# A change to a kernel

A Trainium2 kernel in raw Bass. Each change is traced through the code before it is run; then its result is given, and at the end why.

## The inputs

From the reference program:

~~~python
D_MODEL = 1024
BATCH = 1
SEQ = 256
DEPTH = 1
CHUNK = 64
D_CONV = 512
CONV_WIDTH = 31
N_HEADS = 8
HEAD_DIM = 64
D_ATTN = N_HEADS * HEAD_DIM
D_MIX = D_CONV + D_ATTN
Q_BLOCK = 128
D_FF = 2816
EPS = 1e-6
N_IN = 2 * D_CONV + 3 * D_ATTN + N_HEADS
DEPTH_2 = 2
PLE_DIM = 256
N_A_LAYERS = DEPTH_2 // 2
N_B_LAYERS = DEPTH_2 - N_A_LAYERS
GDN_HEADS = 8
GDN_HEAD_DIM = 128
GDN_WIDTH = GDN_HEADS * GDN_HEAD_DIM
CONV_WIDTH_2 = 4
GDN_CHUNK = 64
SB_HEADS = 8
SB_HEAD_DIM = 128
SB_WIDTH = SB_HEADS * SB_HEAD_DIM
SB_BLOCK = 128
FFN_HIDDEN = -(-8 * D_MODEL // (3 * 256)) * 256
_drawn_inputs = setup_inputs
def setup_inputs(seed=0):
    out = dict(first_inputs(seed))
    for name, value in second_inputs(seed + 1).items():
        if name != "x":
            out[name + "_2"] = value
    return out
def setup_inputs(seed=0):
    import zlib
    import numpy as np
    out = dict(_drawn_inputs(seed))
    spreads = {}
    factors = {'conv_ln_b': 4.036,
     'ffn2_norm': 3.006,
     'ln_mix_2': 3.091,
     'ln_ffn_2': 3.456,
     'ln_ple_2': 8.0,
     'gdn_norm_2': 5.851,
     'kv_norm_2': 5.529,
     'k_norm_2': 8.0,
     'sb_q_norm_2': 8.0}
    for name, (base, spread) in spreads.items():
        noise = np.random.default_rng([zlib.crc32(name.encode()), seed]).standard_normal(out[name].shape)
        drawn = base * np.exp(spread * noise) if base else spread * noise
        out[name] = __import__('jax').numpy.asarray(drawn.astype(out[name].dtype))
    for name, factor in factors.items():
        out[name] = (out[name] * factor).astype(out[name].dtype)
    return out
~~~

## The kernel

This version passes the check below. Parts that the changes do not touch are left out, as marked.

~~~python
from contextlib import ExitStack
import math
import concourse.bass as bass
from concourse import mybir
F32 = mybir.dt.float32
F32R = mybir.dt.float32r
I32 = mybir.dt.int32
ALU = mybir.AluOpType
ACT = mybir.ActivationFunctionType
AX_X = mybir.AxisListType.X
P = 128
EPS = 1e-6
BIG = 1e30
SIGN = -(1 << 31)
def build_program(nc, a, out):
# ... lines 16 to 32 left out
    RAW, SPLIT = 4, 4
# ... lines 34 to 37 left out
    slots, first = [], {}
    BESIDE = NBLK - 2
    def stream_gate_up(name, w, ple=None):
        first[name] = len(slots)
# ... lines 42 to 48 left out
        first[name] = len(slots)
# ... lines 50 to 54 left out
        first[name] = len(slots)
# ... lines 56 to 60 left out
        first[name] = len(slots)
# ... lines 62 to 64 left out
    SEVEN = (1, 2, 4, 5)
    def stream_down(name, w):
        first[name] = len(slots)
        v = w.rearrange("(k p) n -> p k n", p=P)
        for s in range(KF // 2):
            slots.append([(("rows", 2), v[:, 2 * s:2 * s + 2, :])])
            if s in SEVEN:
# ... lines 72 to 96 left out
    wide_slots = {n: KF // 2 + len(SEVEN) if n[:4] == "down" else KD // 2 for n in WIDE}
    pair_at = {s + sum(x < s for x in SEVEN): s for s in range(KF // 2)}
    seven_at = {s + sum(x < s for x in SEVEN): m for m, s in enumerate(SEVEN)}
    SEVEN_SLOTS = [first[f"down{f}"] + i for f in range(4) for i in sorted(seven_at)]
    COMBINED = [w + 1 for w in SEVEN_SLOTS]
# ... lines 102 to 110 left out
    with ExitStack() as ctx:
# ... lines 112 to 129 left out
        bank = [ctx.enter_context(nc.psum_tensor(f"bank{i}", [P, 512], F32)) for i in range(8)]
# ... lines 131 to 257 left out
        G_, GL, ROWA, ROWQ, COL, CKS, CQS, CVN, BETA, TMP = range(10)
        raw_in = [sem(f"raw_in{i}") for i in range(RAW)]
        w_hi, w_half, w_lo, w_used = sem("w_hi"), sem("w_half"), sem("w_lo"), sem("w_used")
# ... lines 261 to 296 left out
        def last_group(name):
            return first[name] + wide_slots[name] - SPLIT
# ... lines 299 to 303 left out
        def _(sp):
            def load_consts():
                done = sem("consts_in")
                sp.dma_start(row_tap[TAPS * CT:, :], a["conv_b"][0].rearrange("(c p) -> c p", p=P)).then_inc(done, 16)
                sp.dma_start(row_tap[0:TAPS * CT, :], a["conv_w"][0].rearrange("k (c p) -> (k c) p", p=P)).then_inc(done, 16)
                sp.dma_start(row_tap4[:], a["gdn_conv_2"][0].rearrange("k (c p) -> (k c) p", p=P)).then_inc(done, 16)
                sp.dma_start(attn_gain[:], a["out_norm_attn"][0].partition_broadcast(P)).then_inc(done, 16)
                sp.dma_start(forget_b[:], a["forget_b"][0].partition_broadcast(P)).then_inc(done, 16)
                sp.dma_start(a_log[:], a["gdn_a_log_2"][0].partition_broadcast(P)).then_inc(done, 16)
                sp.dma_start(dt_bias[:], a["gdn_dt_bias_2"][0].partition_broadcast(P)).then_inc(done, 16)
                sp.dma_start(head_gain[:, GDNG, :], a["gdn_norm_2"][0].partition_broadcast(P)).then_inc(done, 16)
                sp.dma_start(head_gain[:, KG, :], a["k_norm_2"].partition_broadcast(P)).then_inc(done, 16)
                sp.dma_start(head_gain[:, QG, :], a["sb_q_norm_2"][0].partition_broadcast(P)).then_inc(done, 16)
                sp.dma_start(narrow[:, :, 0:H1], a["w_in"][0].rearrange("(k p) n -> p k n", p=P)[:, :, 5 * 512:])\
                    .then_inc(done, 16)
                sp.dma_start(narrow[:, :, H1:H1 + 2 * H2],
                             a["gdn_w_in_2"][0].rearrange("(k p) n -> p k n", p=P)[:, :, 8 * 512:]).then_inc(done, 16)
            for w, pieces in enumerate(slots):
# ... lines 322 to 340 left out
                if w == first["mix"] + 8:
                    sp.wait_ge(w_used, first["mix"])
# ... lines 343 to 373 left out
        def wait_wide(eng, m, t, b):
# ... lines 375 to 378 left out
            else:
                eng.wait_ge(w_used, first[WIDE[m]] + wide_slots[WIDE[m]])
        @block.scalar
        def _(act):
            split_to = [FIRST]
            steps = [0]
            def step(ins):
                steps[0] += 1
                ins.then_inc(sem("act_step"), 1)
                act.wait_ge(sem("act_step"), steps[0])
            def split(n):
                while split_to[0] < min(n, NSLOT):
                    w = split_to[0]
                    act.wait_ge(raw_in[w % RAW], arrived[w])
                    if w in COMBINED:
                        act.wait_ge(sem("seven_w"), COMBINED.index(w) + 1)
                    if w >= SPLIT:
                        act.wait_ge(w_used, w - SPLIT + 1)
                    c = slice(512 if w in SEVEN_SLOTS else 0, SLOT)
                    act.activation(whi[w % SPLIT][:, c], raw[w % RAW][:, c], ACT.Copy).then_inc(w_hi, 1)
                    split_to[0] += 1
            def norm_sum(n, t, ready, value):
# ... lines 401 to 404 left out
                    act.wait_ge(sem("turn_T"), 4 * (i - 1) + 2 * t + 2)
                if n == FINAL + 1:
                    act.wait_ge(sem("norm_ss"), nth(FINAL, t))
                if n == FINAL and t:
                    act.wait_ge(sem("norm_ss"), nth(FINAL + 1, t - 1))
                spare = hnat[:].rearrange("p a b c -> p (a b c)")
                junk = spare if n in (FINAL, FINAL + 1) else xs[:, t, :]
                if whole:
                    act.activation(junk, (xs if n == FINAL + 1 else X)[:, t, :], ACT.Square,
                                   accum_out=sumsq[:, 2 * n + t, 0:1]).then_inc(sem("norm_ss"), 1)
                    return
                for b in range(2):
                    c = slice(b * 512, (b + 1) * 512)
                    if b:
                        act.wait_ge(ready, value)
                    ins = act.activation(junk[:, c], X[:, t, c], ACT.Square, scale=1.0 / ROOT_D, accum_out=sumsq[:, 2 * n + t, b:b + 1])
                ins.then_inc(sem("norm_ss"), 1)
            def turn_hi(name, t, dst=None, halves=range(2)):
                dst = dst or xThi
                for b in halves:
                    act.wait_ge(sem("turn_T"), 4 * turn(name) + 2 * t + b + 1)
                    act.activation(dst[:, 4 * b:4 * b + 4, t * P:(t + 1) * P],
                                   bank[4 + b][:].rearrange("p (k c) -> p k c", k=4),
                                   ACT.Copy).then_inc(sem("turn_hi"), 1)
            def norm(n, m, follows, dst=None, before=None):
                if n == 2:
                    split(first[follows] + 2)
                for t in range(NT):
                    if before:
                        before(t)
                    if n == FINAL + 1:
                        norm_sum(n, t, sem("final_g"), t + 1)
                    elif n != 8:
                        norm_sum(n, t, sem("x_ready"), added(m, t))
                    if follows:
                        split(first[follows] + (ahead(follows) if t else 2))
                    turn_hi(f"n{n}", t, dst)
                    if t == 0 and follows:
                        split(first[follows] + min(ahead(follows), 3))
            def ffn(f):
                def hidden_hi(j):
                    n = block_of(f, j)
                    act.wait_ge(*read(n))
                    act.activation(hidden_tiles(hThi, j), hraw[:, n % 2].rearrange("p b (m q) -> p m b q", m=4),
                                   ACT.Copy).then_inc(sem("ffn_hi"), 1)
                for j in range(NBLK):
                    s = up_slot(f, j)
                    beside = f >= 2 and j == BESIDE
                    if f >= 2 and j == BESIDE - 2:
                        act.wait_ge(sem("p_T"), f - 1)
                        act.activation(pThi[:].rearrange("p k t -> p (k t)"), bank[6][:], ACT.Copy).then_inc(sem("p_hi"), 1)
                    if beside:
                        e = first[f"ple_p{f - 2}"]
                        split(e + SPLIT)
                        for t in range(NT):
                            act.wait_ge(*((sem("pp_mm0"), f - 1) if t == 0 else (w_used, e + 1)))
                            for h in range(2):
                                ins = act.activation(pp[:, t, h * 512:(h + 1) * 512], bank[6 + h][:], ACT.Copy)
                            ins.then_inc(sem("pp_in"), 1)
                            if t == 0:
                                hidden_hi(j - 2)
                    split(s + (0 if j == 0 else 1) + SPLIT)
                    for t in range(NT):
                        if t == 0:
                            act.wait_ge(sem("ffn_mm0"), NBLK * f + j + 1)
                        else:
                            split(s + 1 + SPLIT)
                            act.wait_ge(w_used, s + 2)
                        if f or j >= 2:
                            act.wait_ge(sem("ffn_blk"), NBLK * f + j - 1)
                        act.activation(hnat[:, j % 2, t, :], bank[2 * (j % 2) + t][:, 0:256],
                                       ACT.Silu).then_inc(sem("ffn_silu"), 1)
                    split(s + 2 + SPLIT)
                    if j >= 2 and not beside:
                        hidden_hi(j - 2)
                    if f == 0 and j == 4:
                        act.wait_ge(sem("consts_in"), 16 * N_LOADS)
                        act.activation(narrow_m[:, :, 0, :], narrow[:, :, 0:H1], ACT.Copy)
                        act.activation(narrow_g[:, :, 0, :], narrow[:, :, H1:], ACT.Copy).then_inc(did("narrow_hi"), 1)
                def sums_hi(m):
# ... lines 485 to 496 stand in the diff
                s = first["mix"]
                split(s + 1 + SPLIT)
                act.wait_ge(w_used, s + 2)
                for t in range(NT):
                    ins = act.activation(a_nat[:, t, :], bank[t][:], ACT.Copy)
                ins.then_inc(did("m_a"), 1)
                act.wait_ge(*once("m_flx"))
                act.activation(flT[:], bank[6][0:2 * H1, 0:SEQ], ACT.Copy).then_inc(did("m_flT"), 1)
                act.preload_act_table(ACT.Sigmoid)
                def gate(m):
                    return act.activation(gs[:, 2 * m:2 * m + 2, :].rearrange("p c t -> p (c t)"), bank[1 + 2 * m][:], ACT.Sigmoid)
                act.wait_ge(*once("m_aT"))
                gate(0).then_inc(did("m_sig0"), 1)
                split(s + 2 + SPLIT)
                split(s + 3 + SPLIT)
                act.wait_ge(w_used, s + 4)
                gate(1).then_inc(did("m_sig1"), 1)
                split(s + 4 + SPLIT)
                act.wait_ge(*once("m_z"))
                step(act.activation(zfe[:], zfe[:], ACT.Exp))
                act.activation(zfe[:], zfe[:], ACT.Ln, bias=1.0).then_inc(did("m_ln"), 1)
                split(s + 6 + SPLIT)
                act.wait_ge(*once("m_minus"))
                for i in range(2):
                    for r in range(2):
                        rows = slice(r * D1, (r + 1) * D1)
                        ins = act.activation(qz[rows, 4 * i + r:4 * i + r + 3:2, :],
                                             bank[4 + i][rows, :].rearrange("p (c t) -> p c t", c=2), ACT.Copy, scale=D1 ** -0.5)
                ins.then_inc(did("m_q"), 1)
                act.wait_ge(*once("m_cum"))
                z6 = bank[6][:, 288:288 + NT * H1].rearrange("p (t j r) -> p t j r", t=NT, r=2)
                act.activation(cumx[:, :, :, 0], z6[:, :, :, 1], ACT.Copy)
                act.activation(cumx[:, :, :, D1], z6[:, :, :, 0], ACT.Copy).then_inc(did("m_cum_in"), 1)
                split(s + 7 + SPLIT)
                act.activation(ident_r[:], ident[:], ACT.Copy)
                act.activation(mask_r[:], mask1[:], ACT.Copy)
                split(s + 8 + SPLIT)
                for i in range(2):
                    for r in range(2):
                        rows = slice(r * D1, (r + 1) * D1)
                        ins = act.activation(kz[rows, 4 * i + r:4 * i + r + 3:2, :],
                                             bank[i][rows, :].rearrange("p (c t) -> p c t", c=2), ACT.Copy)
                ins.then_inc(did("m_k"), 1)
                act.wait_ge(*once("m_cumT"))
                for i in range(2):
                    for r in range(2):
                        row = slice((1 - r) * D1, (1 - r) * D1 + 1)
                        ins = act.activation(kz[row, 4 * i + r:4 * i + r + 3:2, :],
                                             bank[4 + i][row, :].rearrange("p (c t) -> p c t", c=2), ACT.Copy)
                ins.then_inc(did("m_cumT_in"), 1)
                split(s + 9 + SPLIT)
                act.preload_act_table(ACT.Exp)
                act.wait_ge(w_used, s + 10)
                for t in range(NT):
                    ins = act.activation(v1[:, t, :], bank[2 + t][:], ACT.Copy)
                ins.then_inc(did("m_v"), 1)
                for h in range(H1 + 2):
                    if h < H1:
                        act.wait_ge(sem("at_nm"), h + 1)
                        if h >= 2:
                            act.wait_ge(sem("at_T"), h - 1)
                        for t in range(NT):
                            c = slice(0, P) if t == 0 else slice(P, 384)
                            ins = act.activation(p2[:, h % 2, c], bank[6 + h % 2][:, c], ACT.Exp, bias=nmx[:, h, t:t + 1],
                                                 accum_out=rsum[:, t, h:h + 1])
                        ins.then_inc(sem("at_exp"), 1)
                    if h >= 2:
                        g = h - 2
                        act.wait_ge(sem("at_T"), g + 1)
                        if g >= 2:
                            act.wait_ge(sem("at_pv"), g - 1)
                        act.activation(pT1[:, g % 2, :], bank[4 + g % 2][:, 0:384], ACT.Copy).then_inc(sem("at_pT"), 1)
                split(s + 10 + SPLIT)
                for t in range(NT):
                    act.wait_ge(sem("a_y"), t + 1)
                    act.activation(xs[:, t, 0:DC], yA[:, t, :], ACT.Square, accum_out=yst[:, t:t + 1]).then_inc(sem("a_ss"), 1)
                act.preload_act_table(ACT.Silu)
                act.wait_ge(*once("c_taps"))
                for c in range(CT):
                    ins = act.activation(y_pe[:, c, :], bank[4 + c][:, 0:SEQ], ACT.Copy)
# ... lines 577 to 599 left out
                split(last_group("mix_out") + SPLIT)
            def mixer2():
                s = first["gdn"]
                split(s + 1 + SPLIT)
                act.wait_ge(w_used, s + 2)
# ... lines 605 to 625 left out
                for b in range(6):
                    split(s + 2 * b + 1 + SPLIT)
                    if b == 5:
# ... lines 629 to 633 left out
                        act.activation(lkq[:], lkq[:], ACT.Copy, scale=-0.5).then_inc(did("g_lkq"), 1)
# ... lines 635 to 641 left out
                    act.wait_ge(w_used, s + 2 * b + 2)
# ... lines 643 to 662 left out
                    if b == 5:
                        decay(UNITS)
                        decay(UNITS + 1)
                        act.wait_ge(w_used, s + 14)
# ... lines 667 to 685 left out
                for q in range(UNITS):
                    t, g = q // HG, q % HG
                    act.wait_ge(sem("g_vn"), q + 1)
                    for h in range(4):
                        ins = act.activation(bv[:, t, (4 * g + h) * P:(4 * g + h + 1) * P], bank[4 + q][:, h * P:(h + 1) * P], ACT.Copy,
                                             scale=vec[:, BETA, t, 4 * g + h:4 * g + h + 1])
# ... lines 692 to 722 left out
                split(last_group("gdn_out") + SPLIT)
            def embed(i, m_before, n):
                norm(n, m_before, f"ple_g{i}")
                m = WIDE.index(f"ple_g{i}")
                split(last_group(f"ple_g{i}") + SPLIT)
# ... lines 728 to 732 left out
            def mixer3(gate):
# ... lines 734 to 774 left out
                act.wait_ge(w_used, s + 2)
# ... lines 776 to 780 left out
                act.wait_ge(w_used, s + 4)
# ... lines 782 to 784 left out
                act.wait_ge(w_used, s + 6)
# ... lines 786 to 791 left out
                act.wait_ge(w_used, s + 8)
# ... lines 793 to 800 left out
                act.wait_ge(w_used, s + 10)
# ... lines 802 to 809 left out
                act.wait_ge(w_used, s + 12)
# ... lines 811 to 817 left out
                split(last_group("sb_out") + SPLIT)
# ... lines 819 to 839 left out
            split(last_group("down0") + SPLIT)
# ... lines 841 to 844 left out
            split(last_group("down1") + SPLIT)
# ... lines 846 to 849 left out
            split(last_group("down2") + SPLIT)
# ... lines 851 to 854 left out
            split(last_group("down3") + SPLIT)
# ... lines 856 to 861 left out
        def _(pool):
            steps = [0]
            def step(ins):
                steps[0] += 1
                ins.then_inc(sem("pool_step"), 1)
                pool.wait_ge(sem("pool_step"), steps[0])
# ... lines 868 to 906 left out
            def mixer1():
                norm(1)
                pool.wait_ge(w_used, first["mix"])
# ... lines 910 to 927 left out
            def mixer2():
# ... lines 929 to 937 left out
                pool.wait_ge(w_used, first["gdn"])
# ... lines 939 to 942 left out
                all_ones = ones[64:, :].unsqueeze(1).broadcast_to([64, 4, P])
                step(pool.tensor_tensor(rows_of[64:], all_ones, all_ones, ALU.subtract))
                pool.memset(u4[:, :, 0:PAD4], 0.0).then_inc(did("g_zero"), 1)
                pool.memset(maskT[:], 0.0)
                pool.memset(same8[:], 1.0)
                pool.memset(S[0:NU], 0.0)
                step(pool.memset(lvl[:], 1.0))
                for c in range(8):
                    pool.memset(inv8[:, c, :, c:c + 1], 1.0)
                v = same8[:].rearrange("p (i j) -> p i j", j=8)
                step(select(v, ALU.is_ge, 0.0, 0, [[-8, 16], [0, 8]], 1))
                select(v, ALU.is_ge, 0.0, 7, [[8, 16], [0, 8]], -1)
                select(maskT[:], ALU.is_ge, -BIG, 0, [[1, P]], -1)
                views = [lvl[:, l - 3, :].rearrange("p (i j) -> p i j", j=2 ** l) for l in range(3, 6)]
                for i, v in enumerate(views):
                    b = 2 ** (i + 3)
                    ins = select(v, ALU.is_ge, 0.0, -b, [[-2 * b, 64 // b], [0, b]], 1)
                step(ins)
                for i, v in enumerate(views):
                    b = 2 ** (i + 3)
                    ins = select(v, ALU.is_ge, 0.0, 2 * b - 1, [[2 * b, 64 // b], [0, b]], -1)
                ins.then_inc(did("g_masks"), 1)
                pool.wait_ge(*once("g_zero"))
                for t in range(NT):
                    root(ors[:, t, :], oms[:, t, :], oss[:, t, :], P, ("g_oss", "g_ors"), t + 1)
            def mixer3():
                norm(7)
                pool.wait_ge(w_used, first["kv"])
                pool.memset(masks[:, BANNED:NOTHING + 1], 0.0)
                step(pool.memset(masks[:, NEG_TRI:NEG_ONE + 1], -1.0))
                select(masks[:, BANNED], ALU.is_ge, -BIG, -1, [[1, P]], -1)
                select(masks[:, NEG_TRI], ALU.is_ge, 0.0, 0, [[-1, P]], 1).then_inc(did("s_masks"), 1)
                for i in range(2):
                    for b in range(2):
                        for t in range(NT):
                            h = slice(4 * b, 4 * b + 4)
                            root(krs[:, i, t, h], kms[:, i, t, h], kss[:, i, t, h], P, ("s_kss", "s_krs"), 4 * i + 2 * b + t + 1)
            def hidden_sums(f):
                for m, s in enumerate(SEVEN):
                    n = len(SEVEN) * f + m
                    pool.wait_ge(sem("ffn_lo"), NBLK * f + s + 1)
                    if n:
                        pool.wait_ge(sem("seven_sum"), n)
                    step(pool.tensor_tensor(h_all[:], hThi[:, s].bitcast(F32), hTlo[:, s].bitcast(F32), ALU.add))
                    v = h_sum[:, m]
                    pool.tensor_tensor(v[:, S3], h_all[:, 2], h_all[:, 0], ALU.subtract)
                    step(pool.tensor_tensor(v[:, S1], h_all[:, 2], h_all[:, 3], ALU.add))
                    step(pool.tensor_tensor(v[:, S2], v[:, S1], h_all[:, 0], ALU.subtract))
                    pool.tensor_tensor(v[:, S4], h_all[:, 1], v[:, S2], ALU.subtract).then_inc(sem("seven_sum"), 1)
            norm(0)
            hidden_sums(0)
            mixer1()
            norm(2)
            hidden_sums(1)
            mixer2()
            norm(5)
            hidden_sums(2)
            norm(6)
            mixer3()
            norm(9)
            hidden_sums(3)
            norm(10)
        @block.vector
        def _(dve):
            split_to = [FIRST]
            steps = [0]
            def step(ins):
                steps[0] += 1
                ins.then_inc(sem("dve_step"), 1)
                dve.wait_ge(sem("dve_step"), steps[0])
            combined = set()
            def combine(w):
                combined.add(w)
                dve.wait_ge(raw_in[w % RAW], arrived[w])
                dve.wait_ge(w_lo, split_done(w + 1 - RAW))
                b = raw[w % RAW][:].rearrange("p (q c) -> p q c", q=4)
                t = raw[(w + 1) % RAW][:].rearrange("p (q c) -> p q c", q=4)
                step(dve.tensor_tensor(t[:, 0:2], b[:, 0:1].broadcast_to([P, 2, 512]), b[:, 1:3], ALU.subtract))
                step(dve.tensor_tensor(t[:, 2], b[:, 2], t[:, 0], ALU.subtract))
                dve.tensor_tensor(t[:, 3], b[:, 3], t[:, 2], ALU.subtract).then_inc(sem("seven_w"), 1)
# ... lines 1023 to 1029 stand in the diff
                    if w in HALVED:
                        c = slice(0, SLOT // 2)
                        dve.tensor_tensor(wlo[w % SPLIT][:, c], raw[w % RAW][:, c], whi[w % SPLIT][:, c].bitcast(F32),
                                          ALU.subtract).then_inc(w_half, 1)
                    c = slice(SLOT // 2 if w in HALVED else 512 if w in SEVEN_SLOTS else 0, SLOT)
                    dve.tensor_tensor(wlo[w % SPLIT][:, c], raw[w % RAW][:, c], whi[w % SPLIT][:, c].bitcast(F32),
                                      ALU.subtract).then_inc(w_lo, 1)
                    split_to[0] += 1
            def norm_scale(n, t):
                if n == 8:
                    dve.wait_ge(sem("turn_T"), 4 * turn("n7") + 2 * t + 2)
                else:
                    dve.wait_ge(sem("norm_rstd"), nth(n, t))
                c = 2 * (7 if n == 8 else n) + t
                dve.wait_ge(sem(f"gain_in{n % 2}"), 16 * (n // 2 + 1))
                if n == FINAL + 1:
                    dve.wait_ge(sem("final_x"), t + 1)
                for b in range(2):
                    part = slice(b * 512, (b + 1) * 512)
                    dve.scalar_tensor_tensor(out=xs[:, t, part], in0=X[:, t, part], scalar=rstd[:, c:c + 1], in1=gain[n % 2][:, part],
                                             op0=ALU.mult, op1=ALU.mult).then_inc(sem("turn_in"), 1)
            def turn_lo(name, t, hi=None, lo=None):
                hi, lo = hi or xThi, lo or xTlo
                for b in range(2):
                    dve.wait_ge(sem("turn_hi"), 4 * turn(name) + 2 * t + b + 1)
                    part = (slice(None), slice(4 * b, 4 * b + 4), slice(t * P, (t + 1) * P))
                    dve.tensor_tensor(lo[part], bank[4 + b][:].rearrange("p (k c) -> p k c", k=4),
                                      hi[part].bitcast(F32), ALU.subtract).then_inc(sem("turn_lo"), 1)
            def norm(n, follows, hi=None, lo=None, before=None):
                if n == 2:
                    split(first[follows] + 2)
                for t in range(NT):
                    if before:
                        before(t)
                    if t and follows:
                        split(first[follows] + min(ahead(follows), 3))
                    norm_scale(n, t)
                    if follows:
                        split(first[follows] + (ahead(follows) if t else 2))
                    turn_lo(f"n{n}", t, hi, lo)
# ... lines 1070 to 1075 stand in the diff
                            out=X[:, t, h * 512:(h + 1) * 512], in0=out_bank(t, h)[:], scalar=scale,
# ... lines 1077 to 1098 stand in the diff
                    dve.wait_ge(sem("ffn_hi"), n + 1)
                    dve.tensor_tensor(hidden_tiles(hTlo, j), hraw[:, n % 2].rearrange("p b (m q) -> p m b q", m=4),
                                      hidden_tiles(hThi, j).bitcast(F32), ALU.subtract).then_inc(sem("ffn_lo"), 1)
                def hidden_blocks(j):
                    n = block_of(f, j)
                    dve.wait_ge(sem("ffn_h"), 2 * n + 2)
                    if n >= 2:
                        dve.wait_ge(*wrote(n - 2))
                    dve.transpose(hblk[:, n % 2].rearrange("p i (m q) -> p m i q", m=4),
                                  hnat[:, j % 2].rearrange("p t (k i q) -> p (t k) i q", k=2, i=4)).then_inc(sem("ffn_blk"), 1)
                for j in range(NBLK):
                    s = up_slot(f, j)
                    if f >= 2 and j == BESIDE - 2:
                        dve.wait_ge(sem("p_hi"), f - 1)
                        dve.tensor_tensor(pTlo[:].rearrange("p k t -> p (k t)"), bank[6][:],
                                          pThi[:].rearrange("p k t -> p (k t)").bitcast(F32), ALU.subtract).then_inc(sem("p_lo"), 1)
                    if f >= 2 and j == BESIDE:
                        split(first[f"ple_p{f - 2}"] + SPLIT)
                        hidden_lo(j - 2)
                    split(s + (0 if j == 0 else 1) + SPLIT)
                    for t in range(NT):
                        if t:
                            split(s + 1 + SPLIT)
                        dve.wait_ge(sem("ffn_silu"), 2 * (NBLK * f + j) + t + 1)
                        dve.tensor_tensor(hnat[:, j % 2, t, :], hnat[:, j % 2, t, :],
                                          bank[2 * (j % 2) + t][:, 256:512], ALU.mult).then_inc(sem("ffn_h"), 1)
                    split(s + 2 + SPLIT)
                    hidden_blocks(j)
                    if j >= 2 and not (f >= 2 and j == BESIDE):
                        hidden_lo(j - 2)
                    if f == 0 and j == 4:
                        setup()
# ... lines 1131 to 1142 stand in the diff
                dve.wait_ge(*once("setup_T"))
                dve.tensor_copy(tap[:].rearrange("p k c -> p (k c)"), bank[7][:, 0:P])
                dve.tensor_copy(tap4[:].rearrange("p k c -> p (k c)"), bank[7][:, P:P + W4 * QKV]).then_inc(did("m_tap"), 1)
                dve.wait_ge(*once("narrow_hi"))
                dve.tensor_tensor(narrow_m[:, :, 1, :], narrow[:, :, 0:H1], narrow_m[:, :, 0, :].bitcast(F32), ALU.subtract)
                dve.tensor_tensor(narrow_g[:, :, 1, :], narrow[:, :, H1:], narrow_g[:, :, 0, :].bitcast(F32), ALU.subtract)\
                   .then_inc(did("narrow_lo"), 1)
            def mixer1():
                s = first["mix"]
                taps = [0, 0]
                def convolve_pair(m, n):
                    until = min(taps[m] + n, TAPS - PE_TAPS)
                    for k in range(taps[m], until):
                        for i in range(2):
                            c = 2 * m + i
                            src = u[:, c, k:k + SEQ]
                            if k == 0:
                                ins = dve.tensor_scalar(y[:, c, :], src, tap[:, k, c:c + 1], chan[:, c:c + 1], ALU.mult, ALU.add)
                            else:
                                dve.wait_ge(sem(f"c_conv{m}"), 2 * (k - 1) + i + 1)
                                ins = dve.scalar_tensor_tensor(out=y[:, c, :], in0=src, scalar=tap[:, k, c:c + 1],
                                                               in1=y[:, c, :], op0=ALU.mult, op1=ALU.add)
                            ins.then_inc(sem(f"c_conv{m}"), 1)
                    taps[m] = until
                def convolve_next():
                    convolve_pair(0 if taps[0] <= taps[1] else 1, 1)
                def convolve(n):
                    for i in range(2 * n):
                        convolve_next()
                def gated_pair(m):
                    dve.tensor_tensor(u[:, 2 * m:2 * m + 2, PAD:], bank[2 * m][:].rearrange("p (c t) -> p c t", c=2),
                                      gs[:, 2 * m:2 * m + 2, :], ALU.mult).then_inc(did(f"m_u{m}"), 1)
                    dve.wait_ge(*once(f"m_u{m}"))
                split(s + 1 + SPLIT)
                dve.wait_ge(*once("m_zero_u"))
                dve.tensor_tensor(diag[:], tap[:, TAPS - PE_TAPS:TAPS, :].rearrange("p k c -> p (k c)").unsqueeze(2)
                                  .broadcast_to([P, CT * PE_TAPS, 32]),
                                  eye32[:, 0:32].unsqueeze(1).broadcast_to([P, CT * PE_TAPS, 32]), ALU.mult).then_inc(did("m_diag"), 1)
                dve.wait_ge(*once("m_sig0"))
                dve.wait_ge(*once("m_aT"))
                gated_pair(0)
                convolve_pair(0, 3)
                split(s + 2 + SPLIT)
                convolve_pair(0, 3)
                split(s + 3 + SPLIT)
                convolve_pair(0, EARLY - 6)
                dve.wait_ge(*once("m_sig1"))
                gated_pair(1)
                split(s + 4 + SPLIT)
                convolve_pair(1, 4)
                dve.wait_ge(*once("m_fl"))
                step(dve.tensor_tensor(zf[:], bank[6][:, SEQ:SEQ + NT * H1].rearrange("p (t h) -> p t h", t=NT),
                                       forget_b[:].unsqueeze(1).broadcast_to([P, NT, H1]), ALU.add))
                dve.scalar_tensor_tensor(out=zfe[:], in0=zf[:], scalar=-1.0, in1=zf[:], op0=ALU.mult, op1=ALU.min)\
                   .then_inc(did("m_z"), 1)
                convolve(2)
                dve.wait_ge(*once("m_ln"))
                dve.scalar_tensor_tensor(out=lf[:], in0=zf[:], scalar=0.0, in1=zfe[:], op0=ALU.min, op1=ALU.subtract)\
                   .then_inc(did("m_lf"), 1)
                convolve(1)
                for i, n in enumerate((4, 3, 1, 0, 0)):
                    convolve(n)
                    split(s + 5 + i + SPLIT)
                for h in range(H1):
                    dve.wait_ge(sem("at_S"), h + 1)
                    dve.tensor_reduce(nmx[:, h, 0:1], bank[6 + h % 2][:, 0:P], AX_X, ALU.max, negate=True)
                    dve.tensor_reduce(nmx[:, h, 1:2], bank[6 + h % 2][:, P:384], AX_X, ALU.max, negate=True).then_inc(sem("at_nm"), 1)
                    convolve_next()
                dve.wait_ge(sem("at_exp"), H1)
                step(dve.reciprocal(rinv[:], rsum[:]))
                convolve(1)
                dve.wait_ge(sem("at_pv"), H1)
                for t in range(NT):
                    dve.tensor_tensor(yA[:, t, :].rearrange("p (h c) -> p h c", h=H1),
                                      bank[2 + t][:].rearrange("p (h c) -> p h c", h=H1),
                                      rinv[:, t, :].unsqueeze(2).broadcast_to([P, H1, D1]), ALU.mult).then_inc(sem("a_y"), 1)
                convolve(TAPS)
                for t in range(NT):
                    dve.wait_ge(sem("a_rs"), t + 1)
                    dve.scalar_tensor_tensor(out=yA[:, t, :], in0=yA[:, t, :], scalar=yrs[:, t:t + 1], in1=attn_gain[:],
# ... lines 1223 to 1251 left out
            def mixer2():
# ... lines 1253 to 1383 left out
                dve.wait_ge(w_used, s + 14)
# ... lines 1385 to 1455 left out
            def embed(i, n):
                add = residual(f"down{2 + i}", 1.0)
                norm(n, f"ple_g{i}", before=add)
                split(last_group(f"ple_g{i}") + SPLIT)
# ... lines 1460 to 1604 left out
        def _(pe):
# ... lines 1606 to 1629 left out
            def turn_T(name, t, halves=range(2)):
                for b in halves:
# ... lines 1632 to 1641 left out
            def seven(f, i):
                w, m, s = first[f"down{f}"] + i, seven_at[i], pair_at[i]
                begins = m == 0
                def product(psum, lhs, at, rhs, fresh):
# ... lines 1646 to 1654 left out
                product(bank[4], hidden(0, 0), ring(w), 1, begins)
                product(bank[7], hidden(0, 1), ring(w), 3, False)
                pe.wait_ge(sem("seven_lo"), len(SEVEN) * f + m + 1)
                product(bank[6], combined(S4), ring(w), 2, False).then_inc(w_used, 1)
                pe.wait_ge(w_lo, split_done(w + 1))
                product(bank[5], combined(S1), ring(w + 1), 0, begins)
                product(bank[1], combined(S3), ring(w + 1), 1, begins)
                product(bank[0], combined(S2), ring(w + 1), 2, begins)
                product(bank[3], hidden(1, 1), ring(w + 1), 3, False).then_inc(w_used, 1)
            def wide(name, src, ready=None, middle=None, pairs=None, order=None, k_ready=None, ready_t=None):
# ... lines 1665 to 1667 left out
                for i, t in order:
                    if src is hT and i not in pair_at:
                        continue
                    if src is hT and i in seven_at:
# ... lines 1672 to 1688 left out
                    if t == NT - 1:
                        ins.then_inc(w_used, 1)
                    elif i == n - 1:
                        ins.then_inc(sem("wide_mm0"), 1)
            def block_rows(s, src, banks, k_ready=None, tilewise=False, done0=None, free=None, beside=None, inside=None):
# ... lines 1694 to 1697 left out
                for h, t in order:
# ... lines 1699 to 1715 left out
                    if t == NT - 1:
                        ins.then_inc(w_used, 1)
            def block_cols(s, src, banks, k_ready=None, halfway=None):
                tiles = [slice(0, SEQ)] if k_ready is None else [slice(t * P, (t + 1) * P) for t in range(NT)]
                for t, tok in enumerate(tiles):
                    for h in range(2):
# ... lines 1722 to 1735 left out
                        if t == len(tiles) - 1:
                            ins.then_inc(w_used, 1)
# ... lines 1738 to 1754 left out
            def ffn(f):
                def first_blocks():
                    s, name = up_slot(f, 0), turn_of_up[f]
                    def part(i, t):
# ... lines 1759 to 1766 left out
                        if t:
                            ins.then_inc(w_used, 1)
# ... lines 1769 to 2090 left out
            def ple_product(i, t):
# ... lines 2092 to 2097 left out
                rows(s, t, pT, 0, 2, [bank[6], bank[7]], True, True).then_inc(sem("pp_mm0") if t == 0 else w_used, 1)
            MIX_ORDER = [(0, 0), (0, 1), (1, 0), (1, 1), (2, 0), (3, 0), (2, 1), (3, 1)]
            def mixer3():
# ... lines 2101 to 2154 left out
                def part(i, t):
# ... lines 2156 to 2160 left out
                    if t:
                        ins.then_inc(w_used, 1)
# ... lines 2163 to 2219 left out
            def first_block():
                for t in range(NT):
                    for h in range(2):
# ... lines 2223 to 2232 left out
                        if t:
                            ins.then_inc(w_used, 1)
# ... lines 2235 to 2273 left out
~~~

## The check

Each version is built for the chip and then run in the instruction-level simulator with its race detector on. The run must end, and the outputs must be finite and agree with the reference within bounds. A version can fail by a data race, a semaphore race, a deadlock, NaN or inf, wrong values, a read of memory that it has not written, or a refusal by the build. The simulator fills memory that was never written with NaN and refuses most reads of bytes that still belong to an earlier tile.

## Change 1, to the kernel above

~~~diff
--- before.py
+++ after.py
@@ -485,12 +485,10 @@
                     act.wait_ge(sem("seven_sum"), len(SEVEN) * f + m + 1)
                     act.activation(sum_hi[:, m], h_sum[:, m], ACT.Copy).then_inc(sem("seven_hi"), 1)
                 act.wait_ge(w_used, first[f"down{f}"])
-                sums_hi(0)
-                sums_hi(1)
+                for m in range(len(SEVEN)):
+                    sums_hi(m)
                 split(first[f"down{f}"] + SPLIT + 2)
                 hidden_hi(NBLK - 2)
-                for m in range(2, len(SEVEN)):
-                    sums_hi(m)
                 split(first[f"down{f}"] + SPLIT + 4)
                 hidden_hi(NBLK - 1)
             def mixer1():
@@ -1023,7 +1021,7 @@
             def split(n):
                 while split_to[0] < min(n, NSLOT):
                     w = split_to[0]
-                    for v in (w, w + 1) if w in COMBINED else (w,):
+                    for v in (w, w + 1) if w in COMBINED[::len(SEVEN)] else (w,):
                         if v in SEVEN_SLOTS and v not in combined:
                             combine(v)
                     dve.wait_ge(w_hi, split_done(w))
@@ -1070,6 +1068,8 @@
             def residual(name, scale):
                 m = WIDE.index(name)
                 def add(t):
+                    if t and name[:4] == "down":
+                        shared_sums(name, 1, scale)
                     for h in range(2):
                         wait_wide(dve, m, t, h)
                         dve.scalar_tensor_tensor(
@@ -1077,22 +1077,20 @@
                             in1=X[:, t, h * 512:(h + 1) * 512], op0=ALU.mult, op1=ALU.add).then_inc(sem("x_ready"), 1)
                 if name[:4] == "down":
                     split(last_group(name) + 2)
-                    shared_sums(first[name] + max(seven_at) + 2, scale)
+                    shared_sums(name, 0, scale)
                 split(last_group(name) + SPLIT)
                 return add
-            def shared_sums(done, scale):
-                def into(product, t, halves):
+            def shared_sums(name, t, scale):
+                def into(product, halves):
                     x = X[:, t, 0:halves * 512].rearrange("p (h c) -> p h c", h=halves)
                     return dve.scalar_tensor_tensor(out=x, in0=product[:].unsqueeze(1).broadcast_to(x.shape), scalar=scale, in1=x,
                                                     op0=ALU.mult, op1=ALU.add)
-                dve.wait_ge(w_used, done)
-                into(bank[4], 0, 2)
-                step(into(bank[4], 1, 2))
-                into(bank[0], 0, 1)
-                step(into(bank[0], 1, 2))
-                into(bank[5], 0, 1)
-                step(into(bank[1], 1, 2))
-                step(into(bank[5], 1, 1))
+                dve.wait_ge(w_used, first[name] + max(seven_at) + 2)
+                step(into(bank[4], 2))
+                step(into(bank[0], 2 if t else 1))
+                if t:
+                    step(into(bank[1], 2))
+                step(into(bank[5], 1))
             def ffn(f):
                 def hidden_lo(j):
                     n = block_of(f, j)
@@ -1131,12 +1129,10 @@
                 def sums_lo(m):
                     dve.wait_ge(sem("seven_hi"), len(SEVEN) * f + m + 1)
                     dve.tensor_tensor(sum_lo[:, m], h_sum[:, m], sum_hi[:, m].bitcast(F32), ALU.subtract).then_inc(sem("seven_lo"), 1)
-                sums_lo(0)
-                sums_lo(1)
+                for m in range(len(SEVEN)):
+                    sums_lo(m)
                 split(first[f"down{f}"] + SPLIT + 2)
                 hidden_lo(NBLK - 2)
-                for m in range(2, len(SEVEN)):
-                    sums_lo(m)
                 split(first[f"down{f}"] + SPLIT + 4)
                 hidden_lo(NBLK - 1)
             def setup():
~~~

### Trace

1. The diff, hunk by hunk.
- Scalar `ffn`: all four `sums_hi(m)` move in front of `split(first[f"down{f}"] + SPLIT + 2)`. Touches `sum_hi`, `h_sum`, `seven_sum`, `seven_hi`.
- Vector `split`: the look-ahead to `w + 1` is kept only for `w in COMBINED[::len(SEVEN)]`. Touches `raw`, `seven_w`.
- `add(t)`: for a `down` name, `t == 1` first calls `shared_sums(name, 1, scale)`.
- `residual`: only `shared_sums(name, 0, scale)` runs before the last split.
- `shared_sums`: takes one `t`, reads banks 4, 0, 5 (and 1 for `t == 1`), with a `step` on each.
- Vector `ffn`: all four `sums_lo(m)` move forward. Touches `sum_lo`, `seven_lo`.

2. Can the earlier `sums_hi(2)` and `sums_hi(3)` hang? They wait for `seven_sum` at 4f+3 and 4f+4. GpSimd produces these after `ffn_lo >= NBLK * f + s + 1` with s = 4 and 5. NBLK is 2816/256 = 11, so the largest wait is 11f+6. Inside the j loop Vector calls `hidden_lo(j - 2)` for j = 2..10, so blocks 0..8 are done and `ffn_lo` reaches 11f+9 without either tail. GpSimd otherwise waits there only on its own `seven_sum` count. No cycle appears.

3. Does the first wait of the tail, `act.wait_ge(w_used, first[f"down{f}"])`, still get enough slots? It is unchanged. Both engines end the loop with `split(s + 2 + SPLIT)`, before the sums. Vector's `sums_lo(m)` waits for `seven_hi`, which Scalar increments without needing any further Vector split. PE needs `seven_lo` only inside `seven`, so raising it sooner cannot block it. The overwrite of `sum_hi` from the previous f is covered by the same `w_used` wait, since the previous down is consumed by then. `sum_lo` follows through `seven_hi`.

4. The look-ahead. With SEVEN = (1, 2, 4, 5) and base B = `first["down"]`, `seven_at` is {1:0, 3:1, 6:2, 8:3}, so the seven slots are B+1, B+3, B+6, B+8 and COMBINED has B+2, B+4, B+7, B+9 per down. A stride of 4 keeps B+2 of each of the four downs. At w = B+2 the look-ahead still combines B+3. At B+4 and B+9 the old look-ahead found no seven slot. Only B+7 changes: B+8 is now combined when w = B+8.

5. Can that late combine deadlock or reorder `seven_w`? The order stays B+1, B+3, B+6, B+8. Scalar splits B+8 without a `seven_w` wait, and waits only at B+9 for the fourth count. Vector calls `combine(B+8)` before waiting for `w_hi` of B+8. Its target is `raw[(B+9) % 4]`, last used by slot B+5, and `dve.wait_ge(w_lo, split_done(w + 1 - RAW))` asks for exactly B+5. That was split before B+6. B+9's low half waits for `w_hi`, which follows `seven_w`. This hunk costs time at most.

6. Arithmetic of the new `shared_sums`. Old t = 0: bank 4 over two halves, bank 0 over one, bank 5 over one. New t = 0: the same. Old t = 1: bank 4 two, bank 0 two, bank 1 two, bank 5 one. New t = 1: the same. The wait is `first[name] + 8 + 2`, equal to the old `done`. Each `into` reads one PSUM operand and SBUF `X`, and each update of the same `X` tile is stepped. So the sums are equal, provided the banks still hold the products when read.

7. Do they at t = 1? The products stand in banks 4, 5, 1 and 0 by `product(bank[4], ...)`, `product(bank[5], combined(S1), ...)` and so on. Vector's `embed` gives the calling order: `add = residual(f"down{2 + i}", 1.0)` then `norm(n, f"ple_g{i}", before=add)`. Inside `norm`, t = 0 runs `before(0)`, `norm_scale(n, 0)`, a split and `turn_lo(f"n{n}", 0, hi, lo)`. Only then does t = 1 run `before(1)`, which holds the new reads.

8. What happens to banks 4 and 5 in trip 0? Scalar's `turn_hi` waits for `turn_T` at 4*turn+1 and 4*turn+2 and copies `bank[4 + b]`, b = 0, 1. Vector's `turn_lo` subtracts from the same `bank[4 + b]`. Hence PE has written the transposes of normalised tile 0 into banks 4 and 5. The transpose body is left out, but both consumers name its destination.

9. Is there a schedule in which `shared_sums(name, 1, scale)` reads first? Vector runs it after `turn_lo(..., 0)`, whose `dve.wait_ge(sem("turn_hi"), 4 * turn(name) + 2 * t + b + 1)` requires Scalar to have copied both halves, which requires both `turn_T` increments. PE must have finished replacing both banks. So `into(bank[4], 2)` adds transposed activations to both halves of `X[:, 1, :]`, and `into(bank[5], 1)` adds more to columns 0:512. The shared products of tile 1, summed over the four seven pairs, are lost from those banks.

10. Is this also a race on banks 4 and 5? Reads for t = 0 are stepped before `norm_scale` raises `turn_in`. The transpose write precedes the late read through `turn_T` and `turn_hi`. For tile 1, `x_ready` and `norm_rstd` stand between the late reads and the next scaling. The sequence looks ordered as far as printed, so the error is in content. The data is finite and written, so neither NaN nor an unwritten read follows.

11. Banks 0 and 1 are a second place. In `mixer1`, `a_nat[:, t, :]` is copied from `bank[t]`, so PE writes mix products into banks 0 and 1. If PE starts tile 0 of `mix` after `turn_lo` of tile 0, its write to bank 0 is unordered with Vector's late `into(bank[0], 2)`. The PSUM page of the Trainium skill says a TensorE write and a VectorE read in one bank and quadrant at once is a collision. The split of two `mix` slots before tile 0's `turn_lo` hints at such an early start, but PE's order there, and Vector's `norm` call after `down0`, are left out. A race is possible, not shown.

12. Size of the value error. It affects all 128 rows of tile 1 after `down2` and `down3` at least. Four of eleven k pairs go through these products, and they are replaced by values of normalised, gained activations of another tile. No tolerance is likely to absorb this.

13. Weighing. The earlier sums and the narrowed look-ahead hold. The deferred half of `shared_sums` reads banks 4 and 5 after the transposes of tile 0 have replaced them, on every schedule of the printed `embed` path. The possible race on bank 0 ranks behind it, since its deciding lines are unseen. The forecast is finite, wrong outputs.

Verdict before the run: it gives wrong values (chance of passing: 3 in 100).

### Result

The version failed with a data race.

~~~text
PsumBankConflict: PSUM bank conflict (core 0): DVE READ(bank0) and the earlier PE WRITE(bank0) both use PSUM bank 0, partitions 0-31, and nothing orders them: the earlier instruction is PE instruction #838 and engine DVE is only synchronized with PE instructions through #808.
Prior Instruction I-6379 :  PE Matmult out=[dt.float32@bank0_set:[[512, 128], [1, 512]]] in=[dt.float32r@whi2_set+512:[[2048, 128], [1, 512]], dt.float32r@xTlo_set+1280:[[2048, 128], [1, 128]]] start_tensor_calc=False stop_tensor_calc=False tile_size=(128, 128) tile_position=(0, 0) 
Current Instruction I-3586 : DVE TensorScalarPtr wait:S[dve_step]>=12 out=[dt.float32@X_set+1024:[[2048, 128], [1, 1024]]] in=[dt.float32@bank0_set:[[512, 128], [0, 2], [1, 512]], 0.5, dt.float32@X_set+1024:[[2048, 128], [1, 1024]]] op0=AluOpType.mult reverse0=False op1=AluOpType.add reverse1=False apply_transpose=False is_tensor_scalar_addr=False is_scalar_tensor_tensor=True is_tensor_tensor_scan=False negate_second_output=False  update:S[dve_step]++1
~~~

## Trying a fix

Step 11 named this as possible. Scalar 0.5 and wait dve_step>=12 (four combines at two steps, three sums of tile 0, bank 4) mark down0's late into(bank[0], 2); PE #838 is likely mix tile 0. Steps 8 and 9 found the same lateness in banks 4 and 5.

~~~diff
--- before.py
+++ after.py
@@ -1069,6 +1069,4 @@
                 m = WIDE.index(name)
                 def add(t):
-                    if t and name[:4] == "down":
-                        shared_sums(name, 1, scale)
                     for h in range(2):
                         wait_wide(dve, m, t, h)
@@ -1076,4 +1074,6 @@
                             out=X[:, t, h * 512:(h + 1) * 512], in0=out_bank(t, h)[:], scalar=scale,
                             in1=X[:, t, h * 512:(h + 1) * 512], op0=ALU.mult, op1=ALU.add).then_inc(sem("x_ready"), 1)
+                    if t == 0 and name[:4] == "down":
+                        shared_sums(name, 1, scale)
                 if name[:4] == "down":
                     split(last_group(name) + 2)
~~~

Tile 1's sums now follow tile 0's x_ready but finish, each stepped, before norm_scale raises turn_in for tile 0. The transposes into banks 4 and 5, and the products made from them, therefore follow the reads. Increment counts and arithmetic stay the same, and no new wait on another engine appears. The remaining risk is an unseen early PE write to a shared bank, or a fault of the other hunks in a later down. Chance of passing: 90 in 100.

The patched version passed the check.

The pass confirms that tile 1's sums, run after tile 0's `x_ready` and before its `turn_in`, are ordered and give right values in the simulator; the patched version was not run on a chip. It cures the fault. It gives up placing tile 1's sums after tile 0's scaling and transposes; they still follow tile 0's `x_ready`. That PE #838 is a `mix` product, and that PE's transposes wait for `turn_in`, rests on left-out lines. The earlier sums and narrower look-ahead passed together with this patch.

## Why change 1 failed

The message gives the deciding rule: two engines use one PSUM bank and the same partitions, and nothing orders them. The PSUM page of the Trainium skill adds that such accesses at once raise `PSUM_COLLISION`. Before the change, both tiles' sums ended before `return add`, ahead of tile 0's `turn_in`. A chip would be harmed in any case, since bank 4 is already overwritten in order (not run).

The trace in hindsight. Step 11 described the reported pair, then closed it with "A race is possible, not shown". Step 13 ranked it behind wrong values because its deciding lines are unseen, and took for granted that a content fault certain on every schedule decides the report. Values are compared only after the run, while the race detector stops at the read.

The printed lines allowed more weight for the race. The late call's own wait, `w_used` at `first[name] + max(seven_at) + 2`, had been met by the call for tile 0, so it could not hold the read against newer PE work. PE's order in the next phase is not printed, so the early write itself is known only from the message.

The content fault of steps 7 to 9 was not reported, since the run had stopped; in the patched version the reads precede `turn_in`, which removes it too. Steps 2 to 6 hold, save that GpSimd in step 2 also waits on its own `pool_step`, which closes no cycle.

To carry over. When a PSUM read is moved past a signal that lets another engine go on, check every bank it reads against all that this engine may now read or write. Where overwritten content and an unordered write are both in play, expect the race detector to speak before the value comparison.
